# A change to a kernel

A Trainium2 kernel in Tile. Each change is traced through the code before it is run; then its result is given, and at the end why.

## The inputs

From the reference program:

~~~python
D_MODEL = 2048
BATCH = 1
SEQ = 512
DEPTH = 2
N_MIXERS = 2
ROPE_THETA = 500000.0
NORM_EPS = 1e-6
BLOCK = 128
POS_OFFSET_MAX = 1024
NEG_INF = -1e30
MLA_HEADS = 16
MLA_Q_RANK = 512
MLA_KV_RANK = 512
MLA_NOPE = 128
MLA_ROPE = 64
MLA_V = 128
MLA_WIDTH = MLA_HEADS * MLA_V
MLA_IN = MLA_Q_RANK + MLA_KV_RANK + MLA_ROPE + MLA_WIDTH
SWA_Q_HEADS = 32
SWA_KV_HEADS = 4
SWA_GROUP = SWA_Q_HEADS // SWA_KV_HEADS
SWA_HEAD_DIM = 64
SWA_WINDOW = 128
SWA_ROPE_DIM = SWA_HEAD_DIM // 4
SWA_WIDTH = SWA_Q_HEADS * SWA_HEAD_DIM
SWA_KV_WIDTH = SWA_KV_HEADS * SWA_HEAD_DIM
SWA_IN = SWA_WIDTH + 2 * SWA_KV_WIDTH + SWA_WIDTH
N_MLA = (DEPTH + 1) // 2
N_SWA = DEPTH // 2
DEPTH_2 = 1
CHUNK = 64
D_MIX = D_MODEL
SB_WIDTH = D_MIX // 2
LRU_WIDTH = D_MIX - SB_WIDTH
SB_HEAD_DIM = 128
SB_HEADS = SB_WIDTH // SB_HEAD_DIM
LRU_BLOCKS = 8
LRU_BLOCK_DIM = LRU_WIDTH // LRU_BLOCKS
CONV_WIDTH = 4
LRU_C = 8.0
Q_BLOCK = 128
EPS = 1e-6
D_IN = 4 * SB_WIDTH + 2 * LRU_WIDTH
def setup_inputs(seed=0):
    out = dict(first_inputs(seed))
    for name, value in second_inputs(seed + 1).items():
        if name != "x":
            out[name + "_2"] = value
    return out
def setup_inputs(seed=0):
    import zlib
    import numpy as np
    out = dict(_drawn_inputs(seed))
    spreads = {}
    factors = {'layer_norm': 3.785,
     'mla_q_norm': 8.0,
     'mla_kv_norm': 7.579,
     'swa_sinks': 6.419,
     'norm_gain_2': 5.326,
     'q_norm_gain_2': 8.0,
     'k_norm_gain_2': 8.0,
     'conv_b_2': 9.647,
     'lru_b_a_2': 64.0,
     'lru_b_x_2': 64.0}
    for name, (base, spread) in spreads.items():
        noise = np.random.default_rng([zlib.crc32(name.encode()), seed]).standard_normal(out[name].shape)
        drawn = base * np.exp(spread * noise) if base else spread * noise
        out[name] = __import__('jax').numpy.asarray(drawn.astype(out[name].dtype))
    for name, factor in factors.items():
        out[name] = (out[name] * factor).astype(out[name].dtype)
    return out
~~~

## The kernel

This version passes the check below. Parts that the changes do not touch are left out, as marked.

~~~python
import math
import numpy as np
import concourse.bass as bass
import concourse.tile as tile
from concourse import mybir
F32 = mybir.dt.float32
F32R = mybir.dt.float32r
BF16 = mybir.dt.bfloat16
I32 = mybir.dt.int32
AF = mybir.ActivationFunctionType
ALU = mybir.AluOpType
AX = mybir.AxisListType
PSUM = bass.MemoryType.PSUM
DRAM = bass.MemoryType.DRAM
P = 128
S = 512
D = 2048
KT = D // P
NB = S // P
EPS = 1e-6
NEG = -1e30
THETA = 500000.0
V_G1, V_G2, V_GF, V_G3 = 0, 16, 32, 48
V_QN, V_KVN = 64, 68
V_QG, V_KG = 72, 73
V_CW, V_CB, V_BA, V_BX, V_LAM = 74, 106, 114, 122, 130
V_SINK = 138
NV = 170
C_ID, C_MASK, C_TRI, C_F1, C_F2 = 0, 128, 384, 512, 513
NC = 514
N_CHUNK = {"1": 110, "2": 104, "3": 130}
def r(start, n):
    return list(range(start, start + n))
def mla_rope_cols(g):
    a = [192 * (4 * g + h) + 128 + d for h in range(4) for d in range(32)]
    b = [c + 32 for c in a]
    return a, b
def swa_group_cols(base, heads, n0):
    hs = [n0 + h for h in range(heads)]
    cols = [base + 64 * h + d for h in hs for d in range(8)]
    cols += [base + 64 * h + 8 + d for h in hs for d in range(8)]
    cols += [base + 64 * h + 16 + d for h in hs for d in range(48)]
    return cols
class Prog:
    def __init__(self, tc, io):
        self.tc = tc
        self.nc = tc.nc
        self.io = io
        self.specs = {"1": [], "2": [], "3": []}
    def chunk(self, layer, blocks):
        nc = self.nc
        spec = self.specs[layer]
        raw = self.wraw.tile([P, 1024], F32, tag="raw", name="wraw")
        nc.sync.dma_start(out=raw, in_=self.io["w" + layer][len(spec)])
        spec.append(blocks)
        parts = []
        for s in range(2):
            sl = slice(512 * s, 512 * s + 512)
            hi = self.whi.tile([P, 512], F32R, tag="hi", name="whi")
            lo = self.wlo.tile([P, 512], F32R, tag="lo", name="wlo")
            nc.scalar.copy(hi, raw[:, sl])
            nc.vector.tensor_sub(lo, raw[:, sl], hi.bitcast(F32))
            parts.append((hi, lo))
        def sub(i, n=P):
            c = i * n
            hi, lo = parts[c // 512]
            c %= 512
            return hi[:, c:c + n], lo[:, c:c + n]
        return sub
    def mm3(self, ps, w, x, start, stop):
        nc = self.nc
        nc.tensor.matmul(ps, w[0], x[0], start=start, stop=False)
        nc.tensor.matmul(ps, w[0], x[1], start=False, stop=False)
        nc.tensor.matmul(ps, w[1], x[0], start=False, stop=stop)
    def mm3s(self, ps, x, w, start, stop, **kw):
        nc = self.nc
        first = nc.tensor.matmul(ps, x[0], w[0], start=start, stop=False, **kw)
        nc.tensor.matmul(ps, x[0], w[1], start=False, stop=False, **kw)
        nc.tensor.matmul(ps, x[1], w[0], start=False, stop=stop, **kw)
        return first
    def proj(self, layer, src, cols, x, ps, order=range(KT)):
        n = len(x)
        for c in range(n // 8):
            sub = self.chunk(layer, [(src, order[8 * c + k], cols) for k in range(8)])
            for k in range(8):
                kk = 8 * c + k
                self.mm3(ps, sub(k), x[kk], kk == 0, kk == n - 1)
    def group_chunk(self, layer, src, colss, order, c):
        n = 8 // len(colss)
        return self.chunk(layer, [(src, order[n * c + k], cols) for k in range(n) for cols in colss])
    def group(self, layer, src, colss, x, pss, order=range(KT), pre=()):
        nm = len(colss)
        n = 8 // nm
        for c in range(KT // n):
            sub = pre[c] if c < len(pre) else self.group_chunk(layer, src, colss, order, c)
            for k in range(n):
                kk = n * c + k
                for m in range(nm):
                    self.mm3(pss[m], sub(nm * k + m), x[kk], kk == 0, kk == KT - 1)
    def split(self, pool, src, tag, name, shape=(P, S), eng=None):
        nc = self.nc
        h = pool.tile(list(shape), F32R, tag=tag + "h", name=name + "_h")
        l = pool.tile(list(shape), F32R, tag=tag + "l", name=name + "_l")
        nc.scalar.copy(h, src)
        (eng or nc.vector).tensor_sub(l, src, h.bitcast(F32))
        return h, l
    def rsqrt(self, pool, m, out):
        nc = self.nc
        y0 = pool.tile([P, S], F32, tag="rs0", name="rs0")
        t = pool.tile([P, S], F32, tag="rs1", name="rs1")
        self.act(y0, m, AF.Ln)
        self.act(y0, y0, AF.Exp, scale=-0.5)
        nc.vector.tensor_mul(t, y0, y0)
        nc.vector.tensor_mul(t, t, m)
        nc.vector.tensor_scalar(t, t, -0.5, 1.5, op0=ALU.mult, op1=ALU.add)
        nc.vector.tensor_mul(out, y0, t)
    def colsum(self, ps, sq):
        h = self.ep.tile([P, S], F32R, tag="rs0", name="csh")
        l = self.ep.tile([P, S], F32R, tag="rs1", name="csl")
        self.nc.scalar.copy(h, sq)
        self.nc.vector.tensor_sub(l, sq, h.bitcast(F32))
        self.nc.tensor.matmul(ps, self.ones, h, start=True, stop=False)
        self.nc.tensor.matmul(ps, self.ones, l, start=False, stop=True)
    def build(self, stop=99):
        self.first = None
        tc, nc, io = self.tc, self.nc, self.io
        def pool(name, bufs=1, side="left", space=None):
            kw = {} if space is None else {"space": space}
            p = tc.alloc_tile_pool(name=name, bufs=bufs, side=side, reuse_waits="tile", **kw)
            return p
# ... lines 131 to 136 left out
        vec = self.vec = cp.tile([P, NV], F32, name="vec")
        cst = self.cst = cp.tile([P, NC], F32, name="cst")
# ... lines 139 to 142 left out
        self.ones = cp.tile([P, P], F32R, name="ones")
        one = ep.tile([P, P], F32, tag="sq", name="one")
        nc.gpsimd.memset(one, 1.0)
        nc.vector.tensor_copy(self.ones, one)
        self.identb = cp.tile([P, P], BF16, name="identb")
        self.maskb = cp.tile([P, 2 * P], BF16, name="maskb")
        nc.vector.tensor_copy(self.identb, self.ident)
        nc.vector.tensor_copy(self.maskb, cst[:, C_MASK:C_MASK + 2 * P])
        self.x2d = dr.tile([KT, P, S], F32, name="x2d")
        self.ylru = dr.tile([8, P, S], F32, name="ylru")
        self.x3d = dr.tile([KT, P, S], F32, name="x3d")
# ... lines 154 to 162 left out
    def trig(self, pool, freq):
        nc, ep = self.nc, self.ep
        cos = pool.tile([P, S], F32, name="cos")
        sin = pool.tile([P, S], F32, name="sin")
        posi = ep.tile([P, S], I32, tag="sg", name="posi", bufs=2)
        nc.sync.dma_start(out=posi, in_=self.io["pos"])
        ang = ep.tile([P, S], F32, tag="rs0", name="ang")
        nc.vector.tensor_copy(ang, posi)
        nc.vector.tensor_scalar(ang, ang, freq, None, op0=ALU.mult)
        n = ep.tile([P, S], F32, tag="rs1", name="tn")
        magic = 1.5 * 2.0 ** 23
        nc.vector.tensor_scalar(n, ang, 1.0 / (2.0 * math.pi), magic, op0=ALU.mult, op1=ALU.add)
        nc.vector.tensor_scalar(n, n, -magic, None, op0=ALU.add)
        c1 = 6.28125
        c2 = float(np.float32(math.floor((2.0 * math.pi - c1) * 2.0 ** 20) / 2.0 ** 20))
        c3 = float(np.float32(2.0 * math.pi - c1 - c2))
        for c in (c1, c2, c3):
            nc.vector.scalar_tensor_tensor(ang, n, -c, ang, op0=ALU.mult, op1=ALU.add)
        lim = float(np.float32(3.1415925))
        nc.vector.tensor_scalar(ang, ang, lim, -lim, op0=ALU.min, op1=ALU.max)
        nc.scalar.activation(sin, ang, AF.Sin)
        nc.scalar.activation(ang, ang, AF.Abs)
        nc.scalar.activation(cos, ang, AF.Sin, scale=-1.0, bias=self.halfpi)
        return cos, sin
    def behind(self, later, first):
        nosync = mybir.DependencyInfo(mybir.DependencyClass.NoSync, mybir.DependencyReason.DATA)
        self.tc.add_manual_dep(later.ins, first.ins.name, nosync, reason="table set order")
    def table_set(self, last):
        pre = self.nc.scalar.preload_act_table_set("natural_log_exp_and_others")
        for x in last:
            self.behind(pre, x)
        return pre
    def act(self, *args, **kw):
        i = self.nc.scalar.activation(*args, **kw)
        if self.first is not None:
            self.behind(i, self.first)
        return i
    def gate(self, yp, m, ps, scale_row, y=None, sig=False):
        nc = self.nc
        if y is None:
            y = yp.tile([P, S], F32, tag=f"y{m}", name=f"y{m}")
        sg = self.ep.tile([P, S], F32, tag="sg", name="sg", bufs=2)
        nc.vector.tensor_mul(y, ps, scale_row)
        act = self.act(sg, y, AF.Sigmoid)
        nc.gpsimd.tensor_mul(y, y, sg)
        return (y, act) if sig else y
    def layer1(self, pool, stop):
        tc, nc, io = self.tc, self.nc, self.io
        vec, cst, cp, ep = self.vec, self.cst, self.cp, self.ep
        self.halfpi = cp.tile([P, 1], F32, name="halfpi")
# ... lines 213 to 218 left out
        ps = tc.alloc_tile_pool(name="ps1", bufs=2, space=PSUM, reuse_waits="tile")
        xg, pre = [], []
        acc = rows.tile([P, S], F32, tag="acc", name="acc1")
        ckv_cols = [r(512 + P * m, P) for m in range(4)]
        for k in range(KT):
            xt = ep.tile([P, S], F32, tag="xt", name="xt", bufs=2)
# ... lines 225 to 229 left out
        cos, sin = self.trig(cpool, cst[:, C_F1:C_F1 + 1])
        def psj():
            return ps.tile([P, S], F32, tag="pj", name="pj", bufs=3)
        def pss():
            return ps.tile([P, S], F32, tag="s", name="s", bufs=2)
        W = "mla_w_in"
        rstd1 = rows.tile([P, S], F32, tag="rstd", name="rstd1")
        m1 = early.tile([P, S], F32, tag="m1", name="m1")
        cn = {}
        for nm, base, gcol in (("kv", 512, V_KVN), ("q", 0, V_QN)):
# ... lines 240 to 243 left out
            cacc = early.tile([P, S], F32, tag="cacc", name="cacc" + nm)
            for m in range(4):
# ... lines 246 to 250 left out
                cr = early.tile([P, S], F32, tag=f"cr{m}", name=f"cr{nm}{m}")
# ... lines 252 to 262 left out
            mc = early.tile([P, S], F32, tag="mc", name="mc")
            nc.vector.scalar_tensor_tensor(mc, sb, 1.0 / 512, m1, op0=ALU.mult, op1=ALU.add)
            sc = early.tile([P, S], F32, tag="sc", name="sc")
# ... lines 266 to 273 left out
        kr = ep.tile([P, S], F32, tag="sg", name="kr", bufs=2)
        nc.vector.tensor_mul(kr, b, rstd1)
        krt = ep.tile([P, S], F32, tag="rs0", name="krt")
# ... lines 277 to 280 left out
        krk = cpool.tile([P, S], F32R, name="krk")
        krl = cpool.tile([64, S], F32R, name="krl")
# ... lines 283 to 285 left out
        Y = []
# ... lines 287 to 292 left out
        tp = pool("l1t", 2)
        qk = {}
        V = {}
        QR = {}
        def do_v(g):
# ... lines 298 to 300 left out
            for t in range(NB):
# ... lines 302 to 306 left out
                h = tp.tile([P, S], F32R, tag="vh", name="vh", bufs=6)
                l = tp.tile([P, S], F32R, tag="vl", name="vl", bufs=6)
# ... lines 309 to 311 left out
        def do_qr(g):
# ... lines 313 to 320 left out
            for i, (ba, bb, op) in enumerate(((b1, b2, ALU.subtract), (b2, b1, ALU.add))):
                t1 = ep.tile([P, S], F32, tag="rs0", name="t1")
                t2 = ep.tile([P, S], F32, tag="rs1", name="t2")
# ... lines 324 to 327 left out
            for h in range(4):
                q = tp.tile([P, S], F32R, tag="QR", name="QR", bufs=6)
# ... lines 330 to 334 left out
        def do_qk(h):
            sub = self.chunk("1", [("mla_w_uq", k, r(192 * h, P)) for k in range(4)] + [("mla_w_ukv", k, r(256 * h, P)) for k in range(4)])
            out = []
            for i, nm in enumerate(("q", "kv")):
# ... lines 339 to 341 left out
                hi = tp.tile([P, S], F32R, tag=f"qk{i}h", name=f"qk{i}h", bufs=3)
                lo = tp.tile([P, S], F32R, tag=f"qk{i}l", name=f"qk{i}l", bufs=3)
                nc.scalar.copy(hi, b)
                nc.vector.tensor_sub(lo, b, hi.bitcast(F32))
                out.append((hi, lo))
            qk[h] = out
        scale = 192.0 ** -0.5
        def scores(h):
            q, k = qk.pop(h)
            qr = QR.pop(h)
            ps_ = []
            for i in range(NB):
                n = P * (i + 1)
                qs = slice(P * i, n)
                sb = pss()
                so = sb[:, 0:n]
                nc.tensor.matmul(so, q[0][:, qs], k[0][:, 0:n], start=True, stop=False)
                nc.tensor.matmul(so, q[0][:, qs], k[1][:, 0:n], start=False, stop=False)
                nc.tensor.matmul(so, q[1][:, qs], k[0][:, 0:n], start=False, stop=False)
                nc.tensor.matmul(so, qr[:, qs], krk[:, 0:n], start=False, stop=False)
                nc.tensor.matmul(so, qr[0:64, qs], krl[:, 0:n], start=False, stop=False)
                nc.tensor.matmul(sb[:, qs], self.identb, self.maskb[:, P:2 * P], start=False, stop=True)
                st = ep.tile([P, 4], F32, tag="st", name="st", bufs=8)
                nc.vector.tensor_reduce(st[:, 0:1], so, axis=AX.X, op=ALU.max)
                nc.vector.tensor_scalar(st[:, 1:2], st[:, 0:1], -scale, None, op0=ALU.mult)
                pt = tp.tile([P, n], F32, tag=f"p{i}", name=f"p{i}")
                nc.scalar.activation(pt, so, AF.Exp, bias=st[:, 1:2], scale=scale, accum_out=st[:, 2:3])
                nc.vector.reciprocal(st[:, 3:4], st[:, 2:3])
                nc.vector.tensor_scalar(pt, pt, st[:, 3:4], None, op0=ALU.mult)
                ps_.append(pt)
            return ps_
        def values(h, ps_):
            o = ps.tile([P, S], F32, tag="o", name="o", bufs=1)
            for j in range(NB):
                n = P * (NB - j)
                tb = ps.tile([P, S], F32, tag="t", name="t", bufs=2)
                for i in range(j, NB):
                    nc.tensor.transpose(tb[:, P * (i - j):P * (i - j) + P], ps_[i][:, P * j:P * j + P], self.ident)
                ph = tp.tile([P, S], F32R, tag="pth", name="pth")
                pl = tp.tile([P, S], F32R, tag="ptl", name="ptl")
                nc.scalar.copy(ph[:, 0:n], tb[:, 0:n])
                nc.vector.tensor_sub(pl[:, 0:n], tb[:, 0:n], ph[:, 0:n].bitcast(F32))
                vh, vl = V[h // 4][j]
                hc = slice(P * (h % 4), P * (h % 4) + P)
                self.mm3(o[:, P * j:S], (vh[:, hc], vl[:, hc]), (ph[:, 0:n], pl[:, 0:n]), j == 0, j == NB - 1)
            nc.vector.tensor_mul(Y[h], o, Y[h])
# ... lines 388 to 393 left out
        for h in range(16):
            nxt = scores(h + 1) if h + 1 < 16 else None
            values(h, ps_)
            ps_ = nxt
            if h % 4 == 0 and h < 12:
                do_qr(h // 4 + 1)
            if h % 4 == 1 and h < 12:
                do_v(h // 4 + 1)
            if h + 3 < 16:
# ... lines 403 to 405 left out
        ysp = pool("l1y", 1, side="right")
        ys = [self.split(ysp, Y[h], f"ys{h}", f"ys{h}") for h in range(16)]
        yp.release()
        xgp = self.xgp = pool("l2x", 1)
        acc = rows.tile([P, S], F32, tag="acc", name="acc2")
        xg = []
        def evac(m, b):
            xr = ep.tile([P, S], F32, tag="xt", name="xr", bufs=2)
            nc.sync.dma_start(out=xr, in_=io["xt"][m])
            nc.vector.tensor_add(xr, xr, b)
            nc.sync.dma_start(out=self.x2d[m], in_=xr)
            xg.append(self.xsplit(xgp, m, xr, vec[:, V_G2 + m:V_G2 + m + 1]))
            self.sqsum(acc, m, xr)
        self.outproj("1", "mla_w_out", ys, psj, [psj(), psj()], evac)
        ysp.release()
        ps.release()
        self.xg2, self.acc2 = xg, acc
    def rope16(self, f, half, cos, sin):
        nc, ep = self.nc, self.ep
        t = ep.tile([P, S], F32, tag="rs0", name="rt")
        u = ep.tile([P, S], F32, tag="rs1", name="ru")
        h2 = 2 * half
        nc.vector.tensor_mul(t[0:h2], f[0:h2], cos[0:h2])
        nc.vector.tensor_mul(u[0:half], f[half:h2], sin[half:h2])
        nc.vector.tensor_mul(u[half:h2], f[0:half], sin[0:half])
        nc.vector.tensor_sub(f[0:half], t[0:half], u[0:half])
        nc.vector.tensor_add(f[half:h2], t[half:h2], u[half:h2])
    def rcols(self, ps, pool, row, name):
        nc = self.nc
        for t in range(NB):
            nc.tensor.transpose(ps[:, P * t:P * t + P], row[:, P * t:P * t + P], self.ident)
        col = pool.tile([P, NB], F32, name=name)
        nc.vector.tensor_copy(col, ps.rearrange("p (t c) -> p t c", t=NB)[:, :, 0])
        return col
    def head_rows(self, heads, h):
        out = []
        for d0, c0, n in ((0, 8 * h, 8), (8, 8 * heads + 8 * h, 8), (16, 16 * heads + 48 * h, 48)):
            while n:
                m = min(n, P - c0 % P)
                out.append((d0, c0 // P, c0 % P, m))
                d0, c0, n = d0 + m, c0 + m, n - m
        return out
    def layer2(self, pool, stop):
        tc, nc, io = self.tc, self.nc, self.io
        vec, cst, cp, ep, rows = self.vec, self.cst, self.cp, self.ep, self.rows
        xg = self.xg2
        W = "swa_w_in"
        yp = pool("l2yp", 1, side="right")
        tp = pool("l2t", 1, side="right")
        ps = tc.alloc_tile_pool(name="ps2", bufs=2, space=PSUM, reuse_waits="tile")
        def psj():
            return ps.tile([P, S], F32, tag="pj", name="pj", bufs=2)
        def pss():
            return ps.tile([P, S], F32, tag="s", name="s", bufs=2)
        banks = [psj(), psj(), pss(), pss()]
        self.group("2", W, [r(2560 + P * m, P) for m in range(4)], xg, banks)
        Y = []
        for m in range(4):
            Y.append(yp.tile([P, S], F32, tag=f"y{m}", name=f"y{m}"))
            nc.scalar.copy(Y[m], banks[m])
        rstd = rows.tile([P, S], F32, tag="rstd", name="rstd2")
        m2 = ep.tile([P, S], F32, tag="sq", name="m2")
# ... lines 468 to 470 left out
        self.rsqrt(ep, m2, rstd)
        cos, sin = self.trig(tp, cst[:, C_F2:C_F2 + 1])
        nsink = tp.tile([P, 32], F32, name="nsink")
        nc.vector.tensor_scalar(nsink, vec[:, V_SINK:V_SINK + 32], -1.0, None, op0=ALU.mult)
        def evac(b, rope):
            f = ep.tile([P, S], F32, tag="sg", name="qf", bufs=2)
            nc.vector.tensor_mul(f, b, rstd)
            if rope:
                self.rope16(f, rope, cos, sin)
            return self.split(tp, f, "qs", "qs")
        def gather(out, p0, src, heads, h, only):
            for d0, t, r0, n in self.head_rows(heads, h):
                if t == only:
                    nc.gpsimd.dma_start(out=out[p0 + d0:p0 + d0 + n].bitcast(F32), in_=src[r0:r0 + n].bitcast(F32))
        kcols = swa_group_cols(2048, 4, 0)
        KK = [tp.tile([P, S], F32R, name=f"kk{g}") for g in range(4)]
        KL = [tp.tile([P, S], F32R, name=f"kl{g}") for g in range(2)]
        for t in range(2):
            b = psj()
            self.proj("2", W, kcols[P * t:P * t + P], xg, b)
            hi, lo = evac(b, 32 if t == 0 else 0)
            for g in range(4):
                gather(KK[g], 0, hi, 4, g, t)
                gather(KK[g], 64, hi, 4, g, t)
                gather(KL[g // 2], 64 * (g % 2), lo, 4, g, t)
        for m in range(4):
            self.gate(yp, m, Y[m], rstd, Y[m])
        rcol = self.rcols(pss(), tp, rstd, "rcol2")
        banks = [psj(), psj(), pss(), pss()]
        for c in range(4):
            sub = self.chunk("2", [(W, 4 * c + k, r(2304, 256)) for k in range(4)])
            for k in range(4):
                kk = 4 * c + k
                for t in range(NB):
                    x = (xg[kk][0][:, P * t:P * t + P], xg[kk][1][:, P * t:P * t + P])
                    self.mm3s(banks[t][:, 0:256], x, sub(k, 256), kk == 0, kk == KT - 1)
        V = []
        for t in range(NB):
            h = tp.tile([P, 256], F32R, name=f"v2h{t}")
            l = tp.tile([P, 256], F32R, name=f"v2l{t}")
            nc.scalar.activation(h, banks[t][:, 0:256], AF.Copy, scale=rcol[:, t:t + 1])
            nc.vector.scalar_tensor_tensor(l, banks[t][:, 0:256], rcol[:, t:t + 1], h.bitcast(F32), op0=ALU.mult, op1=ALU.subtract)
            V.append((h, l))
        for m in range(4, 12):
            b = psj()
            self.proj("2", W, r(2560 + P * m, P), xg, b)
            Y.append(self.gate(yp, m, b, rstd))
        for m in range(12, KT):
            Y.append(yp.tile([P, S], F32, tag=f"y{m}", name=f"y{m}"))
        def late_gate(m):
            b = psj()
            self.proj("2", W, r(2560 + P * m, P), xg, b)
            gx = ep.tile([P, S], F32, tag="rs0", name="gx")
            sg = ep.tile([P, S], F32, tag="rs1", name="sgl")
            nc.vector.tensor_mul(gx, b, rstd)
            nc.scalar.activation(sg, gx, AF.Sigmoid)
            nc.gpsimd.tensor_mul(gx, gx, sg)
            return gx
        QS = {}
        def do_q(g, t):
            for h in range(8):
                if any(x[1] == t for x in self.head_rows(8, h)) and 8 * g + h not in QS:
                    QS[8 * g + h] = tp.tile([P, S], F32R, tag="QS", name="QS", bufs=10)
            qcols = swa_group_cols(0, 8, 8 * g)
            b = psj()
            self.proj("2", W, qcols[P * t:P * t + P], xg, b)
            hi, lo = evac(b, 64 if t == 0 else 0)
            hr = 64 * (g % 2)
            for h in range(8):
                if 8 * g + h in QS:
                    gather(QS[8 * g + h], hr, hi, 8, h, t)
                    gather(QS[8 * g + h], 64 - hr, lo, 8, h, t)
        gx = {}
        def attn(m):
            g = m // 4
            hr = 64 * (g % 2)
            kk, kl = KK[g], KL[g // 2]
            sink = vec[:, V_SINK + 2 * m:V_SINK + 2 * m + 2]
            pr = {}
            o = [None, None]
            def scores(i):
                q = (QS[2 * m], QS[2 * m + 1])
                w = P if i == 0 else 2 * P
                qs = slice(P * i, P * i + P)
                ks = slice(P * (i + 1) - w, P * (i + 1))
                sb = pss()
                s3 = sb[:, 0:2 * w].rearrange("p (a w) -> p a w", a=2)
                for a in range(2):
                    so = sb[:, a * w:a * w + w]
                    nc.tensor.matmul(so, q[a][:, qs], kk[:, ks], start=a == 0, stop=False, skip_group_check=True)
                    nc.tensor.matmul(so, q[a][hr:hr + 64, qs], kl[hr:hr + 64, ks], start=False, stop=False, skip_group_check=True)
                nc.tensor.matmul(s3, self.identb, self.maskb[:, None, 2 * P - w:2 * P].to_broadcast([P, 2, w]), start=False, stop=True, skip_group_check=True)
                st = ep.tile([P, 10], F32, tag="st", name="st", bufs=8)
                mx, nm, l, es, rl = (st[:, 2 * c:2 * c + 2] for c in range(5))
                nc.vector.tensor_reduce(mx, s3, axis=AX.X, op=ALU.max)
                nc.vector.scalar_tensor_tensor(nm, mx, -0.125, nsink[:, 2 * m:2 * m + 2], op0=ALU.mult, op1=ALU.min)
                nc.vector.tensor_add(es, sink, nm)
                nc.scalar.activation(es, es, AF.Exp)
                p = tp.tile([P, 2, w], F32, tag="p", name="p", bufs=4)
                for a in range(2):
                    nc.scalar.activation(p[:, a], s3[:, a], AF.Exp, scale=0.125, bias=nm[:, a:a + 1], accum_out=l[:, a:a + 1])
                nc.vector.tensor_add(l, l, es)
                nc.vector.reciprocal(rl, l)
                for a in range(2):
                    nc.vector.tensor_scalar(p[:, a], p[:, a], rl[:, a:a + 1], None, op0=ALU.mult)
                pr[i] = p
            def values(j):
                tb = ps.tile([P, S], F32, tag="t", name="t", bufs=2)
                w = pr[j].shape[2]
                for a in range(2):
                    nc.tensor.transpose(tb[:, P * a:P * a + P], pr[j][:, a, w - P:w], self.ident)
                    if j < NB - 1:
                        nc.tensor.transpose(tb[:, 256 + P * a:256 + P * a + P], pr[j + 1][:, a, 0:P], self.ident)
                n = 512 if j < NB - 1 else 256
                ph = tp.tile([P, S], F32R, tag="pth", name="pth", bufs=2)
                pl = tp.tile([P, S], F32R, tag="ptl", name="ptl", bufs=2)
                nc.scalar.copy(ph[:, 0:n], tb[:, 0:n])
                nc.vector.tensor_sub(pl[:, 0:n], tb[:, 0:n], ph[:, 0:n].bitcast(F32))
                vh, vl = V[j]
                c = slice(64 * g, 64 * g + 64)
                parts = {0: [(0, 0, 0, 512, True)], 1: [(0, 256, 0, 256, False), (1, 0, 256, 256, True)],
                         2: [(1, 0, 0, 512, False)], 3: [(1, 256, 0, 256, False)]}[j]
                for bank, c0, s0, n, start in parts:
                    if o[bank] is None:
                        o[bank] = ps.tile([P, S], F32, tag="o", name="o", bufs=2)
                    oo = o[bank][0:64, c0:c0 + n]
                    for i, (vv, pp) in enumerate(((vh, ph), (vh, pl), (vl, ph))):
                        nc.tensor.matmul(oo, vv[:, c], pp[:, s0:s0 + n], start=start and i == 0, stop=i == 2, skip_group_check=True)
            def finish(bank):
                if m >= 12 and bank == 0:
                    gx[m] = late_gate(m)
                for a in range(2):
                    y = Y[m][64 * a:64 * a + 64, 256 * bank:256 * bank + 256].rearrange("p (b c) -> p b c", b=2)
                    oo = o[bank][0:64].rearrange("p (b a c) -> p b a c", b=2, a=2)[:, :, a]
                    if m < 12:
                        nc.vector.tensor_mul(y, oo, y)
                    else:
                        g3 = gx[m][64 * a:64 * a + 64, 256 * bank:256 * bank + 256].rearrange("p (b c) -> p b c", b=2)
                        nc.vector.tensor_mul(y, oo, g3)
            def step(j):
                values(j)
                if j % 2:
                    finish(j // 2)
            return [lambda i=i: scores(i) for i in range(NB)], [lambda j=j: step(j) for j in range(NB)]
        order = (1, 2, 3, 0)
        for t in order:
            do_q(0, t)
        items = [attn(m) for m in range(KT)]
        sc = [f for it in items for f in it[0]]
        va = [f for it in items for f in it[1]]
        done = 0
        for n in range(4 * KT):
            while done < min(4 * KT, n + 3):
                sc[done]()
                done += 1
            va[n]()
            if n % 4 == 1 and n // 16 < 3:
                do_q(n // 16 + 1, order[n // 4 % 4])
        self.xgp.release()
        ysp = pool("l2y", 1)
        ys = [self.split(ysp, Y[h], f"ys{h}", f"ys{h}") for h in range(16)]
        tp.release()
        yp.release()
        rows3 = self.rows3 = pool("rows3", 1, side="right")
        xgp = self.xgp = pool("l3x", 1, side="right")
        gg = rows3.tile([P, KT], F32, name="gg")
        nc.vector.tensor_mul(gg, vec[:, V_GF:V_GF + KT], vec[:, V_G3:V_G3 + KT])
        acc = rows.tile([P, S], F32, tag="acc", name="acc3")
        accf = rows3.tile([P, S], F32, tag="accf", name="accf")
        xg = []
        def evac2(m, b):
            xr = ep.tile([P, S], F32, tag="xt", name="xr", bufs=2)
            nc.sync.dma_start(out=xr, in_=self.x2d[m])
            nc.vector.tensor_add(xr, xr, b)
            nc.sync.dma_start(out=self.x3d[m], in_=xr)
            xg.append(self.xsplit(xgp, m, xr, gg[:, m:m + 1]))
            self.sqsum(acc, m, xr)
            self.sqsum(accf, m, xr, vec[:, V_GF + m:V_GF + m + 1])
        self.outproj("2", "swa_w_out", ys, psj, [psj(), psj()], evac2)
        ysp.release()
        ps.release()
        self.xg3, self.acc3, self.accf = xg, acc, accf
    def layer3(self, pool, stop):
        tc, nc, io = self.tc, self.nc, self.io
        vec, cst, cp, ep, rows3 = self.vec, self.cst, self.cp, self.ep, self.rows3
        xg = self.xg3
        W = "w_in_2"
        yp = pool("l3yp", 1)
        lp = pool("l3l", 1)
        ps = tc.alloc_tile_pool(name="ps3", bufs=2, space=PSUM, reuse_waits="tile")
        def psj():
            return ps.tile([P, S], F32, tag="pj", name="pj", bufs=2)
        def pss():
            return ps.tile([P, S], F32, tag="s", name="s", bufs=4)
        Y = [None] * KT
        xr4 = [lp.tile([P, S + 3], F32, tag="xl", name="xl", bufs=4) for m in range(4)]
        banks = [psj(), psj(), pss(), pss()]
        self.group("3", W, [r(4096 + P * m, P) for m in range(4)], xg, banks)
        for m in range(4):
            nc.scalar.copy(xr4[m][:, 3:S + 3], banks[m])
        rstdf = rows3.tile([P, S], F32, tag="rstdf", name="rstdf")
        rstd = rows3.tile([P, S], F32, tag="rstd", name="rstd3")
        mt = rows3.tile([P, S], F32, tag="mt", name="mt")
        mf = ep.tile([P, S], F32, tag="sq", name="mf")
# ... lines 675 to 686 left out
        c4 = rows3.tile([P, 8], F32, name="c4")
        lt = rows3.tile([P, 8], F32, name="lt")
# ... lines 689 to 697 left out
        def lru_a(g, xl, b):
            nc.gpsimd.memset(xl[:, 0:3], 0.0)
            nc.vector.tensor_mul(xl[:, 3:S + 3], b, rstd)
            xc = lp.tile([P, S], F32, tag="xc", name="xc", bufs=2)
            cw = [vec[:, V_CW + 8 * i + g:V_CW + 8 * i + g + 1] for i in range(4)]
            nc.vector.tensor_scalar(xc, xl[:, 3:S + 3], cw[3], vec[:, V_CB + g:V_CB + g + 1], op0=ALU.mult, op1=ALU.add)
            for i in range(3):
                nc.vector.scalar_tensor_tensor(xc, xl[:, i:i + S], cw[i], xc, op0=ALU.mult, op1=ALU.add)
            return xc, self.split(lp, xc, "xcs", "xcs")
        def lru_g(g, xc, xs):
            if g % 4 == 0:
# ... lines 709 to 713 left out
            u = lp.tile([P, S], F32, name=f"lu{g}")
            v = lp.tile([P, S], F32, name=f"lv{g}")
# ... lines 716 to 720 left out
        def lru_r(g):
            y0 = lp.tile([P, S], F32, name=f"lr{g}")
            nc.gpsimd.tensor_scalar(y0, U[g], 1e-18, None, op0=ALU.max)
            self.act(y0, y0, AF.Ln)
            last.append(self.act(y0, y0, AF.Exp, scale=-0.5))
            R0[g] = y0
        def lru_b(g):
            u, v, y0 = U[g], VV[g], R0[g]
            t = lp.tile([P, S], F32, tag="lt", name="lt", bufs=2)
            rec = lp.tile([P, S], F32, tag="lrec", name="lrec", bufs=2)
# ... lines 731 to 742 left out
        def gate_pre(m, col):
            b = psj()
            self.proj("3", W, r(col, P), xg, b)
            return b
        def sb_gate(m):
            b = psj()
            self.proj("3", W, r(3072 + P * m, P), xg, b)
            Y[m], sig = self.gate(yp, m, b, rstd, sig=True)
            last.append(sig)
        def lru_gate(m):
            b = psj()
            self.proj("3", W, r(5120 + P * m, P), xg, b)
            gx = ep.tile([P, S], F32, tag="xt", name="gx", bufs=2)
            sg = ep.tile([P, S], F32, tag="sg", name="sg", bufs=2)
            nc.vector.tensor_mul(gx, b, rstd)
            last.append(self.act(sg, gx, AF.Sigmoid))
            nc.gpsimd.tensor_mul(gx, gx, sg)
            nc.gpsimd.tensor_mul(Y[8 + m], Y[8 + m], gx)
            nc.gpsimd.dma_start(out=self.ylru[m], in_=Y[8 + m])
        xs, bs = {}, {}
        for g in range(8):
# ... lines 764 to 767 left out
            else:
                xl = lp.tile([P, S + 3], F32, tag="xl", name="xl", bufs=4)
# ... lines 770 to 785 left out
        tp = pool("l3t", 1)
        tri = tp.tile([P, P], F32R, name="tri")
        nones = tp.tile([P, P], F32R, name="nones")
        nc.vector.tensor_copy(tri, cst[:, C_TRI:C_TRI + P])
        nc.vector.tensor_scalar(nones, self.ones.bitcast(F32), -1.0, None, op0=ALU.mult)
        qg = rows3.tile([P, 1], F32, name="qg")
# ... lines 792 to 794 left out
        def do_v(g):
# ... lines 796 to 810 left out
            for t in range(NB):
                h = tp.tile([P, 256], F32R, tag="vh", name="vh", bufs=8)
                l = tp.tile([P, 256], F32R, tag="vl", name="vl", bufs=8)
# ... lines 814 to 816 left out
        def do_qk(h):
            out = []
            for i in range(2):
                b = psj()
                self.proj("3", W, r(1024 * i + P * h, P), xg, b)
                raw = ep.tile([P, S], F32, tag="xt", name="raw", bufs=2)
                sq = ep.tile([P, S], F32, tag="sq", name="sqh")
                nc.scalar.copy(raw, b)
                nc.vector.tensor_mul(sq, raw, raw)
                sb = ps.tile([P, S], F32, tag="c", name="c", bufs=1)
                self.colsum(sb, sq)
                ms = ep.tile([P, S], F32, tag="sq", name="ms")
                nc.vector.scalar_tensor_tensor(ms, sb, 1.0 / P, mt, op0=ALU.mult, op1=ALU.add)
                sc = ep.tile([P, S], F32, tag="sg", name="sch", bufs=2)
                self.rsqrt(ep, ms, sc)
                nc.vector.scalar_tensor_tensor(raw, raw, gains[i], sc, op0=ALU.mult, op1=ALU.mult)
                hi = tp.tile([P, S], F32R, tag=f"qk{i}h", name="qkh", bufs=3)
                lo = tp.tile([P, S], F32R, tag=f"qk{i}l", name="qkl", bufs=3)
# ... lines 835 to 839 left out
        Z, SP, O = {}, {}, {}
        def sb_scores(h, j):
# ... lines 842 to 850 left out
            t = tp.tile([P, n], F32, tag="spt", name="spt", bufs=2)
# ... lines 852 to 855 left out
            sh = tp.tile([P, n], F32R, tag=f"sph{j}", name="sph", bufs=2 if j else 1)
            sl = tp.tile([P, n], F32R, tag=f"spl{j}", name="spl", bufs=2 if j else 1)
# ... lines 858 to 860 left out
        def sb_values(h, j):
# ... lines 862 to 869 left out
            w = tp.tile([P, n], F32, tag="spw", name="spw", bufs=1)
            self.act(w, zb, AF.Exp)
            wh = tp.tile([P, n], F32R, tag="wh", name="wh", bufs=2)
            wl = tp.tile([P, n], F32R, tag="wl", name="wl", bufs=2)
            nc.scalar.copy(wh, w)
            nc.vector.tensor_sub(wl, w, wh.bitcast(F32))
            if j == NB - 1:
                O[h] = ps.tile([P, S], F32, tag="o", name="o", bufs=1)
# ... lines 878 to 900 left out
        order = [0, 8, 1, 9, 2, 10, 3, 11, 4, 12, 13, 14, 15, 5, 6, 7]
        ys = {}
        for h in order:
            y = Y[h]
            if h >= 8:
                y = ep.tile([P, S], F32, tag="xt", name="yl", bufs=2)
                nc.sync.dma_start(out=y, in_=self.ylru[h - 8])
            ys[h] = self.split(ysp, y, f"ys{h}", f"ys{h}", eng=nc.gpsimd if h >= 8 else None)
        tp.release()
        yp.release()
        def evac(m, b):
            xr = ep.tile([P, S], F32, tag="xt", name="xr", bufs=2)
            nc.sync.dma_start(out=xr, in_=self.x3d[m])
            nc.vector.scalar_tensor_tensor(xr, xr, vec[:, V_GF + m:V_GF + m + 1], rstdf, op0=ALU.mult, op1=ALU.mult)
            nc.vector.tensor_add(xr, xr, b)
            nc.sync.dma_start(out=io["out"][m], in_=xr)
        self.outproj("3", "w_out_2", [ys[h] for h in order], psj, [psj(), psj(), pss(), pss()], evac, order)
        ysp.release()
        rows3.release()
        ps.release()
    def xsplit(self, pool, k, x, g):
        nc = self.nc
        h = pool.tile([P, S], F32R, tag=f"xh{k}", name=f"xh{k}")
        l = pool.tile([P, S], F32R, tag=f"xl{k}", name=f"xl{k}")
        nc.scalar.activation(h, x, AF.Copy, scale=g)
        nc.vector.scalar_tensor_tensor(l, x, g, h.bitcast(F32), op0=ALU.mult, op1=ALU.subtract)
        return h, l
    def sqsum(self, acc, k, x, g=None):
        nc = self.nc
        kw = {} if g is None else {"scale": g}
        if k == 0:
            nc.scalar.activation(acc, x, AF.Square, **kw)
        else:
            sq = self.ep.tile([P, S], F32, tag="sq", name="sq")
            nc.scalar.activation(sq, x, AF.Square, **kw)
            nc.gpsimd.tensor_add(acc, acc, sq)
    def outproj(self, layer, src, ys, psj, banks, evac, order=range(KT)):
        nb = len(banks)
        self.group(layer, src, [r(P * m, P) for m in range(nb)], ys, banks, order)
        for m in range(nb):
            evac(m, banks[m])
        for m in range(nb, KT):
            b = psj()
            self.proj(layer, src, r(P * m, P), ys, b, order)
            evac(m, b)
def host_arrays(specs, inputs):
    src = {k: np.asarray(inputs[k])[0] for k in ("mla_w_in", "mla_w_uq", "mla_w_ukv", "mla_w_out", "swa_w_in", "swa_w_out", "w_in_2", "w_out_2")}
    for k in ("lru_w_a_2", "lru_w_x_2"):
        src[k] = np.asarray(inputs[k])[0].reshape(1024, P)
    out = {}
    for layer, spec in specs.items():
        w = np.zeros((N_CHUNK[layer], P, 1024), np.float32)
        for i, blocks in enumerate(spec):
            c0 = 0
            for name, k, cols in blocks:
                n = len(cols)
                a = src[name][P * k:P * k + P]
                if cols[-1] - cols[0] == n - 1 and cols == list(range(cols[0], cols[0] + n)):
                    w[i, :, c0:c0 + n] = a[:, cols[0]:cols[0] + n]
                else:
                    w[i, :, c0:c0 + n] = a[:, cols]
                c0 += n
        out["w" + layer] = w
    g = lambda a: np.asarray(a, np.float32).reshape(-1, P).T
    vec = np.zeros((P, NV), np.float32)
    ln = np.asarray(inputs["layer_norm"])
    vec[:, V_G1:V_G1 + 16] = g(ln[0])
    vec[:, V_G2:V_G2 + 16] = g(ln[1])
# ... lines 969 to 978 left out
    vec[:, V_LAM:V_LAM + 8] = g(inputs["lru_lambda_2"])
    vec[:, V_SINK:V_SINK + 32] = np.asarray(inputs["swa_sinks"]).reshape(1, 32)
    out["vec"] = vec
    cst = np.zeros((P, NC), np.float32)
    i = np.arange(P)
    cst[:, C_ID:C_ID + P] = np.eye(P)
    cst[:, C_MASK:C_MASK + P] = np.where(i[None, :] <= i[:, None], NEG, 0.0)
    cst[:, C_MASK + P:C_MASK + 2 * P] = np.where(i[None, :] > i[:, None], NEG, 0.0)
    cst[:, C_TRI:C_TRI + P] = np.where(i[None, :] <= i[:, None], -1.0, 0.0)
    f64 = np.float32(THETA) ** (-np.arange(0, 64, 2, dtype=np.float32) / np.float32(64))
    f16 = np.float32(THETA) ** (-np.arange(0, 16, 2, dtype=np.float32) / np.float32(16))
    cst[:, C_F1] = f64[i % 32]
    cst[:, C_F2] = f16[i % 8]
    out["cst"] = cst
    out["pos"] = np.ascontiguousarray(np.broadcast_to(np.asarray(inputs["positions"]).reshape(1, S), (P, S)))
    out["xt"] = np.ascontiguousarray(np.asarray(inputs["x"])[0].T).reshape(KT, P, S)
    return out
IN_SHAPES = {
    "xt": (KT, P, S), "pos": (P, S), "vec": (P, NV), "cst": (P, NC),
    "w1": (N_CHUNK["1"], P, 1024), "w2": (N_CHUNK["2"], P, 1024), "w3": (N_CHUNK["3"], P, 1024),
}
def kernel(**inputs):
    import concourse.bacc as _bacc
    from concourse.bass_utils import run_bass_kernel_spmd as _run
    nc = _bacc.Bacc("TRN2", target_bir_lowering=False, num_devices=1)
    io = {k: nc.dram_tensor(f"in_{k}_dram", s, I32 if k == "pos" else F32, kind="ExternalInput").ap() for k, s in IN_SHAPES.items()}
    io["out"] = nc.dram_tensor("out_0_dram", (KT, P, S), F32, kind="ExternalOutput").ap()
    with tile.TileContext(nc, schedule_with_timeline_sim=True) as tc:
        prog = Prog(tc, io)
        prog.build()
    arrays = {f"in_{k}_dram": v for k, v in host_arrays(prog.specs, inputs).items()}
    res = _run(nc, [arrays], core_ids=[0])
    out = res.results[0]["out_0_dram"]
    return np.ascontiguousarray(out.reshape(D, S).T).reshape(1, S, D)
~~~

## The check

Each version is built for the chip and then run in the instruction-level simulator with its race detector on. The run must end, and the outputs must be finite and agree with the reference within bounds. A version can fail by a data race, a semaphore race, a deadlock, NaN or inf, wrong values, a read of memory that it has not written, or a refusal by the build. The simulator fills memory that was never written with NaN and refuses most reads of bytes that still belong to an earlier tile. Tile gives a tile its slot at its first write; tiles of one tag take their slots in the order in which the code first writes them, while other ready work may be reordered; a deadlock over slots is found when the kernel is built.

## Change 1, to the kernel above

~~~diff
--- before.py
+++ after.py
@@ -35,12 +35,9 @@
     a = [192 * (4 * g + h) + 128 + d for h in range(4) for d in range(32)]
     b = [c + 32 for c in a]
     return a, b
-def swa_group_cols(base, heads, n0):
-    hs = [n0 + h for h in range(heads)]
-    cols = [base + 64 * h + d for h in hs for d in range(8)]
-    cols += [base + 64 * h + 8 + d for h in hs for d in range(8)]
-    cols += [base + 64 * h + 16 + d for h in hs for d in range(48)]
-    return cols
+def swa_pair_cols(base):
+    head = r(0, 8) + r(16, 24) + r(8, 8) + r(40, 24)
+    return [base + 64 * h + d for h in range(2) for d in head]
 class Prog:
     def __init__(self, tc, io):
         self.tc = tc
@@ -420,16 +417,15 @@
         ysp.release()
         ps.release()
         self.xg2, self.acc2 = xg, acc
-    def rope16(self, f, half, cos, sin):
+    def rope_pair(self, f, cos, sin):
         nc, ep = self.nc, self.ep
         t = ep.tile([P, S], F32, tag="rs0", name="rt")
         u = ep.tile([P, S], F32, tag="rs1", name="ru")
-        h2 = 2 * half
-        nc.vector.tensor_mul(t[0:h2], f[0:h2], cos[0:h2])
-        nc.vector.tensor_mul(u[0:half], f[half:h2], sin[half:h2])
-        nc.vector.tensor_mul(u[half:h2], f[0:half], sin[0:half])
-        nc.vector.tensor_sub(f[0:half], t[0:half], u[0:half])
-        nc.vector.tensor_add(f[half:h2], t[half:h2], u[half:h2])
+        nc.gpsimd.tensor_mul(t, f, cos)
+        for p in range(0, P, 32):
+            q = p ^ 32
+            nc.gpsimd.tensor_mul(u[p:p + 32], f[q:q + 32], sin[q:q + 32])
+        nc.gpsimd.tensor_add(f, t, u)
     def rcols(self, ps, pool, row, name):
         nc = self.nc
         for t in range(NB):
@@ -437,14 +433,6 @@
         col = pool.tile([P, NB], F32, name=name)
         nc.vector.tensor_copy(col, ps.rearrange("p (t c) -> p t c", t=NB)[:, :, 0])
         return col
-    def head_rows(self, heads, h):
-        out = []
-        for d0, c0, n in ((0, 8 * h, 8), (8, 8 * heads + 8 * h, 8), (16, 16 * heads + 48 * h, 48)):
-            while n:
-                m = min(n, P - c0 % P)
-                out.append((d0, c0 // P, c0 % P, m))
-                d0, c0, n = d0 + m, c0 + m, n - m
-        return out
     def layer2(self, pool, stop):
         tc, nc, io = self.tc, self.nc, self.io
         vec, cst, cp, ep, rows = self.vec, self.cst, self.cp, self.ep, self.rows
@@ -472,27 +460,24 @@
         cos, sin = self.trig(tp, cst[:, C_F2:C_F2 + 1])
         nsink = tp.tile([P, 32], F32, name="nsink")
         nc.vector.tensor_scalar(nsink, vec[:, V_SINK:V_SINK + 32], -1.0, None, op0=ALU.mult)
-        def evac(b, rope):
+        def pair(cols):
+            b = psj()
+            self.proj("2", W, cols, xg, b)
             f = ep.tile([P, S], F32, tag="sg", name="qf", bufs=2)
             nc.vector.tensor_mul(f, b, rstd)
-            if rope:
-                self.rope16(f, rope, cos, sin)
-            return self.split(tp, f, "qs", "qs")
-        def gather(out, p0, src, heads, h, only):
-            for d0, t, r0, n in self.head_rows(heads, h):
-                if t == only:
-                    nc.gpsimd.dma_start(out=out[p0 + d0:p0 + d0 + n].bitcast(F32), in_=src[r0:r0 + n].bitcast(F32))
-        kcols = swa_group_cols(2048, 4, 0)
+            self.rope_pair(f, cos, sin)
+            return f
         KK = [tp.tile([P, S], F32R, name=f"kk{g}") for g in range(4)]
-        KL = [tp.tile([P, S], F32R, name=f"kl{g}") for g in range(2)]
+        KL = [tp.tile([P, S], F32R, name=f"kl{g}") for g in range(4)]
         for t in range(2):
-            b = psj()
-            self.proj("2", W, kcols[P * t:P * t + P], xg, b)
-            hi, lo = evac(b, 32 if t == 0 else 0)
-            for g in range(4):
-                gather(KK[g], 0, hi, 4, g, t)
-                gather(KK[g], 64, hi, 4, g, t)
-                gather(KL[g // 2], 64 * (g % 2), lo, 4, g, t)
+            f = pair(swa_pair_cols(2048 + P * t))
+            for a in range(2):
+                kk, kl = KK[2 * t + a], KL[2 * t + a]
+                fa = f[64 * a:64 * a + 64]
+                for half in range(2):
+                    nc.scalar.copy(kk[64 * half:64 * half + 64], fa)
+                for half in range(2):
+                    nc.vector.tensor_sub(kl[64 * half:64 * half + 64], fa, kk[64 * a:64 * a + 64].bitcast(F32))
         for m in range(4):
             self.gate(yp, m, Y[m], rstd, Y[m])
         rcol = self.rcols(pss(), tp, rstd, "rcol2")
@@ -527,29 +512,25 @@
             nc.gpsimd.tensor_mul(gx, gx, sg)
             return gx
         QS = {}
-        def do_q(g, t):
-            for h in range(8):
-                if any(x[1] == t for x in self.head_rows(8, h)) and 8 * g + h not in QS:
-                    QS[8 * g + h] = tp.tile([P, S], F32R, tag="QS", name="QS", bufs=10)
-            qcols = swa_group_cols(0, 8, 8 * g)
-            b = psj()
-            self.proj("2", W, qcols[P * t:P * t + P], xg, b)
-            hi, lo = evac(b, 64 if t == 0 else 0)
-            hr = 64 * (g % 2)
-            for h in range(8):
-                if 8 * g + h in QS:
-                    gather(QS[8 * g + h], hr, hi, 8, h, t)
-                    gather(QS[8 * g + h], 64 - hr, lo, 8, h, t)
+        def do_q(m):
+            f = pair(swa_pair_cols(P * m))
+            QS[m] = []
+            for a in range(2):
+                q = tp.tile([P, S], F32R, tag="QS", name="QS", bufs=8)
+                own = slice(64 * a, 64 * a + 64)
+                oth = slice(64 - 64 * a, 128 - 64 * a)
+                nc.scalar.copy(q[own], f[own])
+                nc.vector.tensor_sub(q[oth], f[own], q[own].bitcast(F32))
+                QS[m].append(q)
         gx = {}
         def attn(m):
             g = m // 4
-            hr = 64 * (g % 2)
-            kk, kl = KK[g], KL[g // 2]
+            kk, kl = KK[g], KL[g]
             sink = vec[:, V_SINK + 2 * m:V_SINK + 2 * m + 2]
             pr = {}
             o = [None, None]
             def scores(i):
-                q = (QS[2 * m], QS[2 * m + 1])
+                q = QS[m]
                 w = P if i == 0 else 2 * P
                 qs = slice(P * i, P * i + P)
                 ks = slice(P * (i + 1) - w, P * (i + 1))
@@ -558,7 +539,7 @@
                 for a in range(2):
                     so = sb[:, a * w:a * w + w]
                     nc.tensor.matmul(so, q[a][:, qs], kk[:, ks], start=a == 0, stop=False, skip_group_check=True)
-                    nc.tensor.matmul(so, q[a][hr:hr + 64, qs], kl[hr:hr + 64, ks], start=False, stop=False, skip_group_check=True)
+                    nc.tensor.matmul(so, q[a][64 * a:64 * a + 64, qs], kl[64 * a:64 * a + 64, ks], start=False, stop=False, skip_group_check=True)
                 nc.tensor.matmul(s3, self.identb, self.maskb[:, None, 2 * P - w:2 * P].to_broadcast([P, 2, w]), start=False, stop=True, skip_group_check=True)
                 st = ep.tile([P, 10], F32, tag="st", name="st", bufs=8)
                 mx, nm, l, es, rl = (st[:, 2 * c:2 * c + 2] for c in range(5))
@@ -612,9 +593,8 @@
                 if j % 2:
                     finish(j // 2)
             return [lambda i=i: scores(i) for i in range(NB)], [lambda j=j: step(j) for j in range(NB)]
-        order = (1, 2, 3, 0)
-        for t in order:
-            do_q(0, t)
+        for m in range(3):
+            do_q(m)
         items = [attn(m) for m in range(KT)]
         sc = [f for it in items for f in it[0]]
         va = [f for it in items for f in it[1]]
@@ -624,8 +604,8 @@
                 sc[done]()
                 done += 1
             va[n]()
-            if n % 4 == 1 and n // 16 < 3:
-                do_q(n // 16 + 1, order[n // 4 % 4])
+            if n % 4 == 1 and n // 4 + 3 < KT:
+                do_q(n // 4 + 3)
         self.xgp.release()
         ysp = pool("l2y", 1)
         ys = [self.split(ysp, Y[h], f"ys{h}", f"ys{h}") for h in range(16)]
@@ -988,7 +968,8 @@
     f64 = np.float32(THETA) ** (-np.arange(0, 64, 2, dtype=np.float32) / np.float32(64))
     f16 = np.float32(THETA) ** (-np.arange(0, 16, 2, dtype=np.float32) / np.float32(16))
     cst[:, C_F1] = f64[i % 32]
-    cst[:, C_F2] = f16[i % 8]
+    j = i % 64
+    cst[:, C_F2] = np.where(j < 8, f16[i % 8], np.where((j >= 32) & (j < 40), -f16[i % 8], 0))
     out["cst"] = cst
     out["pos"] = np.ascontiguousarray(np.broadcast_to(np.asarray(inputs["positions"]).reshape(1, S), (P, S)))
     out["xt"] = np.ascontiguousarray(np.asarray(inputs["x"])[0].T).reshape(KT, P, S)
~~~

### Trace

1. Hunks in order.
 - `swa_pair_cols` replaces `swa_group_cols`: column lists for w2.
 - `rope_pair` replaces `rope16`: ep tags rs0 and rs1, on GpSimd, four 32-partition blocks.
 - `head_rows` goes.
 - `pair` replaces `evac`/`gather`: PSUM tag pj, ep tag sg; the tp tags qsh/qsl and all gather DMAs go.
 - KL grows from 2 to 4 tiles; KK/KL are filled by ScalarE and VectorE.
 - `do_q(m)` handles one head pair; tag QS goes from 10 to 8 slots.
 - `scores` takes rows `64 * a` for the K=64 matmul, PSUM tag s.
 - The do_q schedule changes: three up front, then one every four steps.
 - `cst[:, C_F2]` is rewritten on the host.

2. Columns. With `r(start, n)`, `head` is 0-7, 16-39, 8-15, 40-63: 8+24+8+24 = 64, each dim once. Two heads give 128. In host_arrays `cols[-1] - cols[0]` is 127, but the list is not a range, so `a[:, cols]` is taken. Q and K use the same permutation, so dot products are unchanged; V columns `r(2304, 256)` are not permuted.

3. Chunk count against 104. Group of four: 8. K: 2 pairs x 2 = 4. V: 4. Gates 4-11: 16. Late gates: 8. Q: 16 x 2 = 32. outproj: 4 + 28 = 32. The total is 104, so no chunk index passes the array.

4. Rope arithmetic. Rows 0-7 hold x1 and rows 32-39 hold x2, likewise 64 further up. Frequencies: j<8 is +f, 32<=j<40 is -f, else 0. For p=0, q=32: u[0:8] = x2·sin(-θ) = -x2 sin, and f becomes x1 cos - x2 sin. For p=32, q=0: u = x1 sin, and f becomes x2 cos + x1 sin. p=64 and p=96 pair with 96 and 64. Zero-frequency rows have sin 0, and cos = Sin(halfpi - 0) = 1, so they pass through. `trig` takes Abs before cos, and the magic-number reduction and two-sided clamp accept negative angles. u is written in four pieces covering all 128 rows before the add. Rotation holds.

5. Are the GpSimd operands legal? All are SBUF tiles; PSUM was left behind by VectorE's `nc.vector.tensor_mul(f, b, rstd)`. Both inputs of each block start at q, the output at p, all multiples of 32. The Trainium skill does not forbid an output starting elsewhere than the inputs. It does warn that consecutive Pool instructions are not a barrier between Q7 cores: u[0:32] reads f[32:64], then `nc.gpsimd.tensor_add(f, t, u)` overwrites those rows. These are dependencies on tracked tiles, and Tile generates the waits for them; no manual critical section hides them.

6. K fill. For t=0, a=1: kk = KK[1], fa = f[64:128]. ScalarE writes both halves; then `nc.vector.tensor_sub(kl[...], fa, kk[64 * a:64 * a + 64]...)` reads the half just written, both inputs starting at 64. Two SBUF inputs in one quadrant, so the VectorE hang condition is not met. KK index 2t+a is the head at column 2048+64(2t+a). All 128 rows of KK and KL are written.

7. Q fill and scores. For a=1: q[64:128] = hi, q[0:64] = lo. The K=128 matmul against kk (khi in both halves) gives hi·khi + lo·khi; the K=64 one uses q[a][64a:64a+64] = hi against klo in the same rows. Three products, as before. Heads 2m, 2m+1 belong to group m//4, matching KK[g].

8. Do two row tiles now meet in one bank? In one s bank, a=0 writes with rows 0-63 and a=1 with rows 64-127; formerly both used the same `hr`. The skill's PSUM page says different row tiles must not write one bank at the same time. Issue order is K128(a=0), K64 at row 0, K128(a=1), K64 at row 64, mask K128. The K=128 matmul between the halves occupies all four row groups, so it shares rows with each and keeps the two apart. Matmuls start and complete in program order. Disjoint columns are used, and only the first matmul has `start=a == 0`. The place remains the sharpest for a detector, but the intervening full-array matmul closes it.

9. QS slots, 8, two per m. do_q(0..2) takes 6; n=1 do_q(3) takes 8. At n=5, do_q(4) needs m=0's slots; `min(4 * KT, n + 3)` has issued sc[0..7], all of m=0's readers. Middle: n=25 do_q(9) reuses m=5, whose readers sc[20..23] are issued (28 done). Last: n=49 do_q(15) reuses m=11, sc[44..47], issued (52 done). First use: sc[16] at n=14 comes after do_q(4) at n=5; sc[60] at n=58 comes after n=49. No missing key, no cycle here.

10. rs0 is shared with the late gate. At n=49 `va[49]` runs step(1) of m=12, so `gx[m] = late_gate(m)` takes rs0 and holds it until finish(1) at n=51. The same n=49 then calls do_q(15), whose `t` also wants rs0. Formerly the last do_q was at n=45. Does this cycle? If ep has one slot (its pool line is left out), t waits for gx[12]'s release, needing values(2), values(3) and the finish muls of m=12. Those need sc[48..51], all issued before do_q(15), plus PSUM t and o and tp pth/ptl. None of them needs rs0, rs1, sg, pj or QS[15].

11. Could an engine be blocked behind t? t's first write is a GpSimd multiply; the finish muls are VectorE and ready without it. Tile lets other ready work pass a write that lacks a slot. The ops depending on f's rotation (ScalarE copies, VectorE subs) are not ready and do not stand in front. Next rs0 tile, late_gate(13)'s gx at n=53, comes after t, which rope frees once its add is done. u in rs1 follows sgl(12), freed by the gate multiply. QS[15] is wanted only from sc[60]. So this is a stall, provided the scheduler passes the waiting write.

12. Space: KL adds 4 KiB per partition; qsh/qsl remove 4 KiB, and two QS slots remove 4 KiB. Net shrink of 4 KiB. PSUM tags are unchanged: pj 2, s 2, t 2, o 2 make 8 banks.

13. Removed names: no printed line still uses `head_rows`, `swa_group_cols`, `rope16`, `gather` or layer2's first `evac`. `self.halfpi` is made in layer1 from cp before layer2's trig.

14. Weighing: values, slots, chunk count and space agree. The riskiest new access is rs0 at n=49, where t is requested while gx[12] lives; it closes because `done < min(4 * KT, n + 3)` has already issued the scores that finish(1) needs. Second is the pair of row tiles in one s bank, separated by the K=128 matmul. The forecast is a pass, with a slot deadlock as the main alternative.

Verdict before the run: it passes the check (chance of passing: 69 in 100).

### Result

The version failed with a data race.

~~~text
PsumBankConflict: PSUM bank conflict (core 0): PE WRITE(s_8167) and the earlier PE WRITE(s_8167) both use PSUM bank 2, partitions 0-31, and nothing orders them: the earlier instruction is PE instruction #4462 and engine PE is only synchronized with PE instructions through #4412. PSUM collision: two Tensor Engine matmuls from different row tiles (stationary operands at SBUF partitions 0 and 64, tiling mode 64x128) write the same PSUM bank quadrant (partitions 0-127 and 0-127) without ordering. The PE array runs different row tiles of one tiling mode concurrently; on trn2 this is NRT error 1004 (PSUM_COLLISION) at 4 or more fp32 columns per matmul and silently wrong sums at 1-2 columns.
Prior Instruction I-8169 :  PE Matmult out=[dt.float32@s_8167_set:[[512, 128], [1, 128]]] in=[dt.float32r@kl0_6863_set:[[512, 64], [1, 128]], dt.float32r@QS_7991_set:[[512, 64], [1, 128]]] start_tensor_calc=False stop_tensor_calc=False tile_size=(64, 128) tile_position=(0, 0) 
Current Instruction I-8171 :  PE Matmult out=[dt.float32@s_8167_set+128:[[512, 128], [1, 128]]] in=[dt.float32r@kl0_6863_set+32768:[[512, 64], [1, 128]], dt.float32r@QS_7994_set+32768:[[512, 64], [1, 128]]] start_tensor_calc=False stop_tensor_calc=False tile_size=(64, 128) tile_position=(64, 0) 
~~~

## Why change 1 failed

Another version passed the same check. Against the failing version:

~~~diff
--- before.py
+++ after.py
@@ -539,7 +539,7 @@
                 for a in range(2):
                     so = sb[:, a * w:a * w + w]
                     nc.tensor.matmul(so, q[a][:, qs], kk[:, ks], start=a == 0, stop=False, skip_group_check=True)
-                    nc.tensor.matmul(so, q[a][64 * a:64 * a + 64, qs], kl[64 * a:64 * a + 64, ks], start=False, stop=False, skip_group_check=True)
+                    nc.tensor.matmul(so, q[a][:, qs], kl[:, ks], start=False, stop=False, skip_group_check=True)
                 nc.tensor.matmul(s3, self.identb, self.maskb[:, None, 2 * P - w:2 * P].to_broadcast([P, 2, w]), start=False, stop=True, skip_group_check=True)
                 st = ep.tile([P, 10], F32, tag="st", name="st", bufs=8)
                 mx, nm, l, es, rl = (st[:, 2 * c:2 * c + 2] for c in range(5))
~~~

In `scores(i)` the new line `nc.tensor.matmul(so, q[a][64 * a:64 * a + 64, qs], kl[64 * a:64 * a + 64, ks], ...)` takes its stationary rows from partition 0 for a=0 and 64 for a=1. Both write `sb`, one PSUM bank: columns 0-127 and, at offset 128 (so w = P, i = 0), the next 128. The message gives I-8169 at `tile_position=(0, 0)` and I-8171 at `(64, 0)`, `tile_size=(64, 128)`, same bank, all 128 partitions, unordered. The K=128 matmul of a=1 is issued between them in program order, but the checker does not count it as ordering the pair.

Rule: the PSUM page (AWS's tiling guide) says different row tiles may not access one bank at the same time; Tile's notes say TensorE pairs get queue order only, not enough across row tiles.

The unchanged scheme used one `hr` per m for both heads, so both were on the same row tile.

The repair's `q[a][:, qs]`, `kl[:, ks]` makes every score matmul K=128, so no row tiles remain: a cure. It also adds lo·klo, a small, legitimate product, since `kl` holds klo in both halves.

On a chip, concurrent row tiles of one tiling mode in one bank × quadrant raise error 1004 at 4 or more fp32 columns per matmul (128 here), as the skill measured. Whether the K=128 matmul between keeps these two apart there is not run.

The trace in hindsight. Step 8 found the very pair and closed it wrongly. It said the K=128 matmul "occupies all four row groups, so it shares rows with each and keeps the two apart", an inference about array occupancy. It leaned on "Matmuls start and complete in program order", which the tensor page does say, yet the PSUM page still demands that software synchronise different row tiles, and the tensor page describes such matmuls overlapping. Disjoint columns do not help: the skill measured collisions by bank × quadrant. The printed code showed all that was needed: `64 * a` inside `for a in range(2)` with a single `sb`, against the former `hr` fixed for each m.

Step 14 then ranked this second, behind a slot-deadlock worry at n=49; the run stopped at the bank conflict and the passing version, which leaves that schedule unchanged, built and ran, so no deadlock over slots existed there.

To carry over. When a change makes the start partition of a K=64 matmul operand depend on an inner loop index, check whether the iterations write one PSUM bank; a full-array matmul issued between the two row tiles does not count as ordering them for this checker.
